# A change to a kernel

A Trainium2 kernel in Tile. Each change is traced through the code before it is run; then its result is given, and at the end why.

## The inputs

From the reference program:

~~~python
D_MODEL = 1024
BATCH = 1
SEQ = 256
DEPTH = 2
HEAD_DIM = 64
N_MOBA_HEADS = 8
N_FOX_HEADS = 8
N_ATTN_HEADS = N_MOBA_HEADS + N_FOX_HEADS
ATTN_WIDTH = N_ATTN_HEADS * HEAD_DIM
ROPE_DIMS = HEAD_DIM // 4
ROPE_THETA = 500000.0
MOBA_BLOCK = 256
MOBA_TOPK = 3
MOBA_QCHUNK = 64
FOX_QBLOCK = 128
FOX_BIAS_MEAN = 2.0
D_RNN = 1280
N_RNN_BLOCKS = 10
RNN_BLOCK_W = D_RNN // N_RNN_BLOCKS
CONV_WIDTH = 4
RG_C = 8.0
D_FF = 2816
N_EXPERTS = 8
TOP_K = 2
D_EXPERT = 3584
MOE_BLOCK = 256
N_EVEN_LAYERS = (DEPTH + 1) // 2
N_ODD_LAYERS = DEPTH // 2
NORM_EPS = 1e-6
kernel_name = "hybrid_moba_fox_rglru_moe"
~~~

The reference program's inputs, by name, type and shape:

~~~text
x: float32 [1, 256, 1024]
c: float32 [1, 1024]
w_ada: float32 [2, 1024, 6144]
b_ada: float32 [2, 6144]
norm_g: float32 [2, 4, 1024]
attn_w_in: float32 [1, 1024, 3080]
fox_b_f: float32 [1, 8]
attn_w_out: float32 [1, 1024, 1024]
ffn_w_gate: float32 [1, 1024, 2816]
ffn_w_up: float32 [1, 1024, 2816]
ffn_w_down: float32 [1, 2816, 1024]
lru_w_in: float32 [1, 1024, 2560]
lru_conv_w: float32 [1, 4, 1280]
lru_conv_b: float32 [1, 1280]
lru_w_a: float32 [1, 10, 128, 128]
lru_b_a: float32 [1, 1280]
lru_w_x: float32 [1, 10, 128, 128]
lru_b_x: float32 [1, 1280]
lru_lambda: float32 [1, 1280]
lru_w_out: float32 [1, 1280, 1024]
moe_w_router: float32 [1, 1024, 8]
moe_b_router: float32 [1, 8]
moe_w_gate: float32 [1, 8, 1024, 3584]
moe_w_up: float32 [1, 8, 1024, 3584]
moe_w_down: float32 [1, 8, 3584, 1024]
~~~

## The kernel

This version passes the check below. Parts that the changes do not touch are left out, as marked.

~~~python
from contextlib import ExitStack
import concourse.bass as bass
import concourse.tile as tile
from concourse.bass import ds
from concourse import mybir
from concourse._compat import with_exitstack
F32 = mybir.dt.float32
F32R = mybir.dt.float32r
BF16 = mybir.dt.bfloat16
U32 = mybir.dt.uint32
I32 = mybir.dt.int32
AF = mybir.ActivationFunctionType
ALU = mybir.AluOpType
AX = mybir.AxisListType
PSUM = bass.MemoryType.PSUM
P = 128
D = 1024
S = 256
KT = 8
EPS = 1e-6
NEG = -1.0e30
N_RNN = 10
N_EXP = 8
N_CH = 7
SUB = 1024
NRAW = 8
NHL = 5
SM_SPEC = [
# ... lines 29 to 33 left out
SM = {}
# ... lines 35 to 38 left out
SM_COLS = _o
CAPS = [256, 128, 128, 64, 64, 64, 64]
MOE_ORDER = [(u, c) for u in (0, 2, 3) for c in range(N_CH)]
# ... lines 42 to 45 left out
def unit_order(chunks):
    out, prev = [], None
    for u, c in chunks:
        out += [(u, c, 0), (u, c, 1)]
        if prev:
            out.append((*prev, 2))
        prev = (u, c)
    return out + [(*prev, 2)]
def dense_plan():
    def ada(layer, s):
        return [("ada", layer, s, j) for j in range(KT)]
    def mix(main, fill):
        out, nf = [], len(fill) // 2
        nm = len(main) // 2
        done = 0
        for i in range(nm):
            out += main[2 * i:2 * i + 2]
            want = min(nf, -(-(i + 1) * nf * 6 // (nm * 5)))
            while done < want:
                out += fill[2 * done:2 * done + 2]
                done += 1
        return out + fill[2 * done:]
    plan = ada(0, 1) + ada(0, 0)
    att = [("v", h, i) for h in range(2) for i in range(4)]
# ... lines 70 to 88 left out
    plan += mix(lru[:10], ada(1, 5)) + lru[10:]
    assert len(plan) % 2 == 0
    return plan
@with_exitstack
def trunk_kernel(ctx, tc, xin, cbc, sm_d, at_d, wd, wm, out, stage=9):
    nc = tc.nc
    ctx.enter_context(tc.manual_schedule())
    V, A, T, G, SY = nc.vector, nc.scalar, nc.tensor, nc.gpsimd, nc.sync
    const = ctx.enter_context(tc.tile_pool(name="const", bufs=1))
    raws = ctx.enter_context(tc.tile_pool(name="raws", bufs=NRAW))
    hl = ctx.enter_context(tc.tile_pool(name="hl", bufs=NHL))
    tmp = ctx.enter_context(tc.tile_pool(name="tmp", bufs=2))
    ps = ctx.enter_context(tc.tile_pool(name="ps", bufs=1, space=PSUM))
    def bank(tag, bufs=1, dt=F32, shape=(P, 512)):
        return ps.tile(list(shape), dt, name=tag, tag=tag, bufs=bufs)
    def wbank():
        return bank("B", 4)
    x = const.tile([P, 2, D], F32, name="x")
    sm = const.tile([P, SM_COLS], F32, name="sm")
    pd = ExitStack()
    poolD = pd.enter_context(tc.tile_pool(name="poolD", bufs=1))
    cond = poolD.tile([P, D], F32, name="cond")
    SY.dma_start(cond, cbc)
    modc = const.tile([P, 96], F32, name="modc")
    mhalf = const.tile([P, 2], F32, name="mhalf")
    G.memset(mhalf, -0.5)
    def C(name):
        o, w = SM[name]
        return sm[:, o:o + w]
    ident = C("ident")
    A.activation(cond, cond, AF.Silu)
    class Stream:
        def __init__(s, pages, kinds):
            s.pages, s.kinds = pages, kinds
            s.dma_at = 0
            s.at = 0
            s.raw = {}
            s.ready = []
            s.held = 0
        def load(s, n=NRAW):
            while s.dma_at < len(s.pages) and s.dma_at < s.at // 2 + n:
                t = raws.tile([P, 2 * SUB], F32, name="raw")
                src = s.pages[s.dma_at]()
                SY.dma_start(t, src if len(src.shape) == 2 else src.rearrange("a p c -> p (a c)"))
                s.raw[s.dma_at] = t
                s.dma_at += 1
        def step(s):
            s.load()
            kind = s.kinds[s.at]
            src = s.raw[s.at // 2][:, (s.at % 2) * SUB:(s.at % 2 + 1) * SUB]
            s.at += 1
            if kind[0] == "ada":
                _, layer, which, j = kind
                col = layer * 48 + which * 8 + j
                V.tensor_tensor_reduce(src, src, cond, 1.0, 0.0, op0=ALU.mult, op1=ALU.add,
                                       accum_out=modc[:, col:col + 1])
            elif kind[0] != "pad":
                hi = hl.tile([P, SUB], F32R, name="whi")
                lo = hl.tile([P, SUB], F32R, name="wlo")
                A.activation(hi, src, AF.Copy)
                V.tensor_tensor(lo, src, hi.bitcast(F32), op=ALU.subtract)
                s.ready.append((hi, lo, kind))
        def fill(s, cap=NHL):
            s.load()
            while s.at < len(s.kinds):
                k = s.kinds[s.at][0]
                if len(s.ready) + s.held >= cap and (k not in ("ada", "pad") or cap < NHL):
                    break
                s.step()
            s.load()
        def next(s, want=None):
            if not s.ready:
                s.fill(s.held + 1)
            hi, lo, kind = s.ready.pop(0)
            assert want is None or kind[0] == want, (kind, want)
            s.held += 1
            return hi, lo, kind
        def done(s, n=1):
            s.held -= n
            s.fill()
    plan = dense_plan()
    n_dense = wd.shape[0]
    assert n_dense == len(plan) // 2
    pages = [lambda i=i: wd[i] for i in range(n_dense)]
    kinds = list(plan)
    regs = {}
    def ranked(r, i):
        def get():
            if r not in regs:
                regs[r] = SY.value_load(regs["perm"][0:1, r:r + 1], min_val=0, max_val=N_EXP - 1)
            return wm[ds(regs[r], 1), i]
        return get
# ... lines 181 to 186 left out
    ws = Stream(pages, kinds)
    def mods(layer, which):
        o = layer * 48 + which * 8
        return modc[:, o:o + 8], C("ada_b")[:, o:o + 8]
    def norm_g(layer, i):
        o = (layer * 4 + i) * 8
        return C("norm_g")[:, o:o + 8]
    def pre_mod(layer, sc, sh, gi):
        a = const.tile([P, 8], F32, name="modA", bufs=2)
        b = const.tile([P, 8], F32, name="modB", bufs=2)
        m, bias = mods(layer, sc)
        V.scalar_tensor_tensor(a, m, 1.0, bias, op0=ALU.add, op1=ALU.add)
        V.tensor_tensor(a, a, norm_g(layer, gi), op=ALU.mult)
        m, bias = mods(layer, sh)
        V.tensor_tensor(b, m, bias, op=ALU.add)
        return a, b
    grow = const.tile([P, D], F32, name="grow")
    def gate_rows(layer, which, gi):
        g = tmp.tile([P, 8], F32, name="gcol")
        m, bias = mods(layer, which)
        V.tensor_tensor(g, m, bias, op=ALU.add)
        V.tensor_tensor(g, g, norm_g(layer, gi), op=ALU.mult)
        for h in range(2):
            b = wbank()
            for k in range(4):
                T.matmul(b[:, k * P:(k + 1) * P], g[:, h * 4 + k:h * 4 + k + 1].to_broadcast([P, P]),
                         ident, start=True, stop=True)
            A.activation(grow[:, h * 512:(h + 1) * 512], b, AF.Copy)
    def rstd(parts):
        v = tmp.tile([P, 1], F32, name="var", bufs=4)
        V.scalar_tensor_tensor(v, parts[:, 0:1], EPS, parts[:, 1:2], op0=ALU.add, op1=ALU.add)
        r = tmp.tile([P, 1], F32, name="rstd", bufs=4)
        G.tensor_tensor(r, v, mhalf[:, 0:1], op=ALU.pow)
        return r
    def sumsq(src_halves):
        parts = tmp.tile([P, 2], F32, name="parts", bufs=4)
        for h in range(2):
            sq = tmp.tile([P, 512], BF16, name="sq", bufs=1)
            A.activation(sq, src_halves[h], AF.Square, scale=1.0 / 32, accum_out=parts[:, h:h + 1])
        return parts
    def new_xs():
        return const.tile([P, 2, D], F32, name="xs", tag="xs", bufs=1)
    def pre_norm(tt, xs):
        r = rstd(sumsq([x[:, tt, :512], x[:, tt, 512:]]))
        for h in range(2):
            c = slice(h * 512, (h + 1) * 512)
            V.tensor_scalar(xs[:, tt, c], x[:, tt, c], r, None, op0=ALU.mult)
    def post_norm(tt, y):
        r = rstd(sumsq(y))
        yg = tmp.tile([P, D], F32, name="yg", bufs=1)
        for h in range(2):
            V.tensor_tensor(yg[:, h * 512:(h + 1) * 512], y[h], grow[:, h * 512:(h + 1) * 512],
                            op=ALU.mult)
        for h in range(2):
            c = slice(h * 512, (h + 1) * 512)
            V.scalar_tensor_tensor(x[:, tt, c], yg[:, c], r, x[:, tt, c], op0=ALU.mult, op1=ALU.add)
    def transposes(xs, tt, banks):
        for k in range(KT):
            T.transpose(banks[k // 2][:, (k % 2) * 256 + tt * P:(k % 2) * 256 + (tt + 1) * P],
                        xs[:, tt, k * P:(k + 1) * P], ident)
    def split(hi, lo, v32, act=False):
        if act:
            A.activation(hi, v32, AF.Copy)
        else:
            V.tensor_copy(hi, v32)
        V.tensor_tensor(lo, v32, hi.bitcast(F32), op=ALU.subtract)
    def make_hT(banks, a, b, pool, lo=True, fill=False):
        h32 = None if lo else pool.tile([P, KT, S], F32, name="h32", bufs=1)
        hi = pool.tile([P, KT, S], F32R, name="hThi", tag="hThi", bufs=1) if lo else None
        lw = pool.tile([P, KT, S], F32R, name="hTlo", tag="hTlo", bufs=1) if lo else None
        for k in range(KT):
            v32 = pool.tile([P, S], F32, name="v32", bufs=2) if lo else h32[:, k]
            A.activation(v32, banks[k // 2][:, (k % 2) * 256:(k % 2) * 256 + 256], AF.Identity,
                         scale=a[:, k:k + 1], bias=b[:, k:k + 1])
            if lo:
                split(hi[:, k], lw[:, k], v32)
            if fill and k % 2:
                ws.fill(k // 2 + 1)
        return h32, hi, lw
    def mm3(o, lh, ll, rh, rl, start, stop):
        T.matmul(o, lh, rh, start=start, stop=False)
        T.matmul(o, lh, rl, start=False, stop=False)
        T.matmul(o, ll, rh, start=False, stop=stop)
    def wstat(o, w, hi, lo):
        wh, wl, _ = w
        for k in range(KT):
            c = slice(k * P, (k + 1) * P)
            mm3(o, wh[:, c], wl[:, c], hi[:, k], lo[:, k], k == 0, k == KT - 1)
    def y_banks():
        return [[bank("y0"), bank("y1")], [bank("t", 2), bank("t", 2)]]
    def down(Y, tt, yh, yl, w, start, stop):
        for h in range(2):
            c = slice(h * 512, (h + 1) * 512)
            mm3(Y[tt][h], yh, yl, w[0][:, c], w[1][:, c], start, stop)
    def finish(Y, last, nxt):
        banks = None
        xs = new_xs() if nxt else None
        for tt in range(2):
            for i, (w, yh, yl, st) in enumerate(last):
                down(Y, tt, yh(tt), yl(tt), w, st, i == len(last) - 1)
            if tt == 1:
                ws.done(len(last))
            post_norm(tt, Y[tt])
            if nxt:
                pre_norm(tt, xs)
        if nxt:
            banks = [wbank() for _ in range(4)]
            for tt in range(2):
                transposes(xs, tt, banks)
        return banks, xs
    def store():
        SY.dma_start(out.rearrange("(t p) d -> p t d", p=P), x)
    pa = ExitStack()
    poolA = pa.enter_context(tc.tile_pool(name="poolA", bufs=1))
    qk32 = {}
    for j in range(8):
        for kind in "qk":
            qk32[kind, j] = poolA.tile([P, S], F32, name=f"{kind}32_{j}")
    vhi = poolA.tile([P, 2, D], F32R, name="vhi")
    vlo = poolA.tile([P, 2, D], F32R, name="vlo")
    id8 = poolA.tile([8, 8], F32R, name="id8")
    c8h = poolA.tile([8, S], F32R, name="c8h")
    c8l = poolA.tile([8, S], F32R, name="c8l")
    pb = ExitStack()
    poolH = pb.enter_context(tc.tile_pool(name="poolH", bufs=1))
    at = poolH.tile([P, 640], F32, name="at")
    cosT, sinT, rot = at[:, 0:256], at[:, 256:512], at[:, 512:640]
    ws.load(2)
    SY.dma_start(x, xin.rearrange("(t p) d -> p t d", p=P))
    ws.load(4)
    SY.dma_start(sm, sm_d)
    ws.load()
    xs = new_xs()
    banks = [wbank() for _ in range(4)]
    for tt in range(2):
        pre_norm(tt, xs)
        transposes(xs, tt, banks)
    wf_hi = poolH.tile([P, 64], F32R, name="wf_hi")
    wf_lo = poolH.tile([P, 64], F32R, name="wf_lo")
    split(wf_hi, wf_lo, C("wf"))
    V.tensor_copy(id8, ident[:8, :8])
    for i in range(16):
        ws.step()
    ma, mb = pre_mod(0, 1, 0, 0)
    ws.load()
    SY.dma_start(at, at_d)
    _, hi, lo = make_hT(banks, ma, mb, poolH, fill=True)
    ws.fill()
    for h in range(2):
        vb = [bank("y0"), bank("y1")] if h == 0 else [bank("t", 2), bank("t", 2)]
        for i in range(4):
            w = ws.next("v")
            for kk in range(2):
                k = 2 * i + kk
                c = slice(kk * 512, kk * 512 + 512)
                for tt in range(2):
                    t = slice(tt * P, tt * P + P)
                    mm3(vb[tt], hi[:, k, t], lo[:, k, t], w[0][:, c], w[1][:, c], k == 0, k == 7)
            ws.done()
        for tt in range(2):
            c = slice(h * 512, h * 512 + 512)
            A.activation(vhi[:, tt, c], vb[tt], AF.Copy)
            V.tensor_tensor(vlo[:, tt, c], vb[tt], vhi[:, tt, c].bitcast(F32), op=ALU.subtract)
    fb = wbank()
    for k in range(KT):
        c = slice(k * 8, k * 8 + 8)
        mm3(fb[:8, :S], wf_hi[:, c], wf_lo[:, c], hi[:, k], lo[:, k], k == 0, k == 7)
    z = poolH.tile([8, S], F32, name="fz")
    A.activation(z, fb[:8, :S], AF.Identity, bias=C("bf")[:8])
    za = poolH.tile([8, S], F32, name="fza")
    V.scalar_tensor_tensor(za, z, -1.0, z, op0=ALU.mult, op1=ALU.max)
    A.activation(za, za, AF.Exp, scale=-1.0)
    A.activation(za, za, AF.Ln, bias=1.0)
    V.scalar_tensor_tensor(z, z, 0.0, za, op0=ALU.min, op1=ALU.subtract)
    V.tensor_scalar(z, z, -8.0, None, op0=ALU.mult)
    ones8 = poolH.tile([8, S], F32, name="ones8")
    V.memset(ones8, 1.0)
    V.tensor_tensor_scan(za, ones8, z, 0.0, op0=ALU.mult, op1=ALU.add)
    split(c8h, c8l, za)
    def rope_tail(kind, j, rb):
        q32 = qk32[kind, j]
        t2 = poolH.tile([P, S], F32, name="rt2", bufs=2)
        V.tensor_tensor(t2, rb[:, :S], sinT, op=ALU.mult)
        G.tensor_tensor(q32, q32, cosT, op=ALU.mult)
        V.tensor_tensor(q32, t2, q32, op=ALU.add)
    pend = None
    for i in range(16):
        w = ws.next()
        kind, j = w[2]
        b = wbank()
        wstat(b[:, :S], w, hi, lo)
        ws.done()
        if pend:
            rb = wbank()
            T.matmul(rb[:, :S], rot, qk32[pend], start=True, stop=True)
            rope_tail(*pend, rb)
            pend = None
        A.activation(qk32[kind, j], b[:, :S], AF.Copy)
        if j < 4:
            pend = (kind, j)
    pb.close()
    pb = ExitStack()
    poolB = pb.enter_context(tc.tile_pool(name="poolB", bufs=1))
    gate_rows(0, 2, 1)
    mask = C("mask")
    pts = []
    for i in range(2):
        ph = poolB.tile([P, 512], F32R, name=f"pth{i}")
        pl = poolB.tile([P, 512], F32R, name=f"ptl{i}")
        V.memset(ph[:, 384:512].bitcast(F32), 0.0)
        V.memset(pl[:, 384:512].bitcast(F32), 0.0)
        pts.append((ph, pl))
    def halves(p):
        sp = []
        for kind in "qk":
            a = poolB.tile([P, S], F32R, name=kind + "hi", bufs=2)
            b = poolB.tile([P, S], F32R, name=kind + "lo", bufs=2)
            split(a, b, qk32[kind, p], True)
            sp += [a, b]
        return sp
    def scores(p, sp):
        qh, ql, kh, kl = sp
        mx = poolB.tile([P, 4], F32, name="mx", bufs=2)
        res = []
        for hh in range(2):
            r = slice(hh * 64, hh * 64 + 64)
            sb = wbank()
            for tt in range(2):
                t = slice(tt * P, tt * P + P)
                o = sb[:, tt * S:(tt + 1) * S]
                if p >= 4:
                    head = (p - 4) * 2 + hh
                    one = id8[:, head:head + 1].to_broadcast([8, P])
                    T.matmul(o, one, c8h, start=True, stop=False)
                    T.matmul(o, one, c8l, start=False, stop=False)
                mm3(o, qh[r, t], ql[r, t], kh[r], kl[r], p < 4, True)
            pr = poolB.tile([P, 384], F32, name="pr", bufs=4)
            V.tensor_tensor_reduce(pr[:, :P], sb[:, :P], mask[:, P:], 1.0, -3.0e38, op0=ALU.add,
                                   op1=ALU.max, accum_out=mx[:, hh * 2:hh * 2 + 1])
            V.tensor_tensor_reduce(pr[:, P:], sb[:, S:], mask, 1.0, -3.0e38, op0=ALU.add, op1=ALU.max,
                                   accum_out=mx[:, hh * 2 + 1:hh * 2 + 2])
            res.append(pr)
        V.tensor_scalar(mx, mx, -0.125, None, op0=ALU.mult)
        return res, mx
    def exps(res, mx):
        sums = poolB.tile([P, 4], F32, name="sums", bufs=2)
        for hh in range(2):
            for tt in range(2):
                c = slice(0, P) if tt == 0 else slice(P, 384)
                j = hh * 2 + tt
                A.activation(res[hh][:, c], res[hh][:, c], AF.Exp, scale=0.125, bias=mx[:, j:j + 1],
                             accum_out=sums[:, j:j + 1])
        return sums
    def norms(res, sums):
        V.reciprocal(sums, sums)
        for hh in range(2):
            for tt in range(2):
                c = slice(0, P) if tt == 0 else slice(P, 384)
                r = sums[:, hh * 2 + tt:hh * 2 + tt + 1]
                if tt:
                    V.tensor_scalar(res[hh][:, c], res[hh][:, c], r, None, op0=ALU.mult)
                else:
                    A.activation(res[hh][:, c], res[hh][:, c], AF.Copy, scale=r)
    def turn(p, res):
        for hh in range(2):
            pr = res[hh]
            b = wbank()
            T.transpose(b[:, 0:P], pr[:, P:2 * P], ident)
            T.transpose(b[:, P:2 * P], pr[:, 0:P], ident)
            T.transpose(b[:, 2 * P:3 * P], pr[:, 2 * P:3 * P], ident)
            ph, pl = pts[hh]
            A.activation(ph[:, :384], b[:, :384], AF.Copy)
            V.tensor_tensor(pl[:, :384], b[:, :384], ph[:, :384].bitcast(F32), op=ALU.subtract)
    def heads_out(p):
        b = wbank()
        c = slice(p * P, p * P + P)
        for hh in range(2):
            ph, pl = pts[hh]
            for kt in range(2):
                t = slice(kt * 256, kt * 256 + 256)
                mm3(b[:, hh * 256:hh * 256 + 256], vhi[:, kt, c], vlo[:, kt, c], ph[:, t], pl[:, t],
                    kt == 0, kt == 1)
        oh = poolB.tile([P, S], F32R, name="oh", bufs=2)
        ol = poolB.tile([P, S], F32R, name="ol", bufs=2)
        for hh in range(2):
            r = slice(hh * 64, hh * 64 + 64)
            src = b[r, hh * 256:hh * 256 + 256]
            A.activation(oh[r], src, AF.Copy)
            V.tensor_tensor(ol[r], src, oh[r].bitcast(F32), op=ALU.subtract)
        return oh, ol
    Y = y_banks()
    def o_of(t):
        return lambda tt: t[:, (1 - tt) * P:(2 - tt) * P]
    probs, outs = {}, {}
    sp = halves(0)
    for p in range(10):
        if p < 8:
            res, mx = scores(p, sp)
        if 0 <= p - 1 < 8:
            turn(p - 1, probs.pop(p - 1))
        if p < 8:
            sums = exps(res, mx)
            if p < 7:
                sp = halves(p + 1)
            norms(res, sums)
            probs[p] = res
        if 0 <= p - 2 < 7:
            w = ws.next("wo")
            oh, ol = outs.pop(p - 2)
            for tt in range(2):
                down(Y, tt, o_of(oh)(tt), o_of(ol)(tt), w, p == 2, False)
        if 0 <= p - 1 < 8:
            outs[p - 1] = heads_out(p - 1)
        if 0 <= p - 2 < 7:
            ws.done()
    w = ws.next("wo")
    oh, ol = outs.pop(7)
    ma, mb = pre_mod(0, 4, 3, 2)
    banks, _ = finish(Y, [(w, o_of(oh), o_of(ol), False)], stage > 1)
    if stage == 1:
        store()
        pb.close(); pa.close(); pd.close()
        return
    pb.close()
    pa.close()
    pa = ExitStack()
    poolH = pa.enter_context(tc.tile_pool(name="poolF", bufs=1))
    _, hi, lo = make_hT(banks, ma, mb, poolH)
    Y = y_banks()
    for c in range(6):
        n = 4 if c < 5 else 2
        bs = [wbank() for _ in range(n)]
        acts = []
        for j in range(n):
            w = ws.next("fg")
            wstat(bs[j][:, :S], w, hi, lo)
            ws.done()
        for j in range(n):
            w = ws.next("fu")
            wstat(bs[j][:, S:], w, hi, lo)
            ws.done()
            sg = poolH.tile([P, S], F32, name="sg", bufs=2)
            A.activation(sg, bs[j][:, :S], AF.Silu)
            a32 = poolH.tile([P, S], F32, name="a32", bufs=2)
            V.tensor_tensor(a32, sg, bs[j][:, S:], op=ALU.mult)
            ah = poolH.tile([P, S], F32R, name="ah", bufs=5)
            al = poolH.tile([P, S], F32R, name="al", bufs=5)
            split(ah, al, a32, True)
            acts.append((ah, al))
        def part(t):
            return lambda tt: t[:, tt * P:(tt + 1) * P]
        if c == 4:
            gate_rows(0, 5, 3)
        if c < 5:
            for j in range(n):
                w = ws.next("fd")
                for tt in range(2):
                    down(Y, tt, part(acts[j][0])(tt), part(acts[j][1])(tt), w, c == 0 and j == 0, False)
                ws.done()
        else:
            last = []
            for j in range(n):
                last.append((ws.next("fd"), part(acts[j][0]), part(acts[j][1]), False))
            ma, mb = pre_mod(1, 1, 0, 0)
            banks, _ = finish(Y, last, stage > 2)
    if stage == 2:
        store()
        pa.close(); pd.close()
        return
    pa.close()
    pa = ExitStack()
    poolR = pa.enter_context(tc.tile_pool(name="poolR", bufs=1))
    _, hi, lo = make_hT(banks, ma, mb, poolR)
    lam = C("lam")
    s8 = poolR.tile([P, N_RNN], F32, name="s8")
    s4 = poolR.tile([P, N_RNN], F32, name="s4")
    e1 = poolR.tile([P, N_RNN], F32, name="e1")
    e2 = poolR.tile([P, N_RNN], F32, name="e2")
    e3 = poolR.tile([P, N_RNN], F32, name="e3")
    msk = poolR.tile([P, N_RNN], F32, name="msk")
    V.scalar_tensor_tensor(e1, lam, -1.0, lam, op0=ALU.mult, op1=ALU.max)
    A.activation(e1, e1, AF.Exp, scale=-1.0)
    V.tensor_scalar(e2, e1, 1.0, None, op0=ALU.add)
    A.activation(s8, e2, AF.Ln)
    V.tensor_scalar(e2, e2, -1.0, None, op0=ALU.add)
    V.tensor_scalar(msk, e2, 0.0, None, op0=ALU.is_equal)
    V.tensor_tensor(e3, e2, msk, op=ALU.add)
    V.reciprocal(e3, e3)
    V.tensor_tensor(s8, s8, e1, op=ALU.mult)
    V.tensor_tensor(s8, s8, e3, op=ALU.mult)
    V.tensor_tensor(e1, e1, msk, op=ALU.mult)
    V.tensor_tensor(s8, s8, e1, op=ALU.add)
    V.tensor_scalar(e2, lam, -1.0, 0.0, op0=ALU.mult, op1=ALU.max)
    V.tensor_tensor(s8, s8, e2, op=ALU.add)
    V.tensor_scalar(s4, s8, 4.0, None, op0=ALU.mult)
    V.tensor_scalar(s8, s8, -8.0, None, op0=ALU.mult)
    conv = poolR.tile([P, N_RNN, S], F32, name="conv")
    rg = poolR.tile([P, N_RNN, S], F32, name="rg", tag="rg")
    aa = poolR.tile([P, N_RNN, S], F32, name="aa")
    ge = poolR.tile([P, N_RNN, S], F32, name="ge")
    cw, cb_ = C("conv_w"), C("conv_b")
    axw, yts = [], []
    for n in range(N_RNN):
        w = ws.next("lg")
        if n % 2 == 0:
            b = wbank()
        wstat(b[:, (n % 2) * S:(n % 2 + 1) * S], w, hi, lo)
        ws.done()
        if n % 2:
            A.activation(ge[:, n - 1:n + 1], b.rearrange("p (a b) -> p a b", a=2), AF.Gelu_apprx_tanh)
    def conv_step(n, b):
        u = b[:, :S]
        cv = conv[:, n]
        A.activation(cv, u, AF.Identity, scale=cw[:, 30 + n:31 + n], bias=cb_[:, n:n + 1])
        for j in (2, 1, 0):
            sft = 3 - j
            V.scalar_tensor_tensor(cv[:, sft:], u[:, :S - sft], cw[:, j * 10 + n:j * 10 + n + 1], cv[:, sft:],
                                   op0=ALU.mult, op1=ALU.add)
        ch = poolR.tile([P, S], F32R, name="ch", bufs=2)
        cl = poolR.tile([P, S], F32R, name="cl", bufs=2)
        split(ch, cl, cv, True)
        return ch, cl
    def gates_step(n, ch, cl):
        w = axw[n // 4]
        b = wbank()
        for g in range(2):
            c = slice((n % 4) * 256 + g * P, (n % 4) * 256 + g * P + P)
            mm3(b[:, g * S:(g + 1) * S], w[0][:, c], w[1][:, c], ch, cl, True, True)
        A.activation(rg[:, n], b[:, :S], AF.Sigmoid, bias=C("rb_a")[:, n:n + 1])
        ig = poolR.tile([P, S], F32, name="ig", bufs=2)
        A.activation(ig, b[:, S:], AF.Sigmoid, bias=C("rb_x")[:, n:n + 1])
        V.tensor_tensor(conv[:, n], conv[:, n], ig, op=ALU.mult)
        if n in (3, 7, 9):
            ws.done()
    def decay(a, z):
        for n in range(a, z):
            A.activation(aa[:, n], rg[:, n], AF.Exp, scale=s8[:, n:n + 1])
        for n in range(a, z):
            A.activation(rg[:, n], rg[:, n], AF.Tanh, scale=s4[:, n:n + 1])
        A.activation(rg[:, a:z], rg[:, a:z], AF.Sqrt)
    ys = []
    def recur(n):
        if not ys:
            ys.append(poolR.tile([P, 8, S], F32R, name="yh", tag="hThi"))
            ys.append(poolR.tile([P, 8, S], F32R, name="yl", tag="hTlo"))
        V.scalar_tensor_tensor(rg[:, n], aa[:, n], 1.0, rg[:, n], op0=ALU.add, op1=ALU.mult)
        V.tensor_tensor(rg[:, n], rg[:, n], conv[:, n], op=ALU.mult)
        V.tensor_tensor_scan(conv[:, n], aa[:, n], rg[:, n], 0.0, op0=ALU.mult, op1=ALU.add)
        V.tensor_tensor(conv[:, n], conv[:, n], ge[:, n], op=ALU.mult)
        split(ys[0][:, n % 8], ys[1][:, n % 8], conv[:, n], True)
    pend = []
    for n in range(N_RNN):
        if n in (2, 6):
            axw.append(ws.next("ax"))
        w = ws.next("lu")
        b = wbank()
        wstat(b[:, :S], w, hi, lo)
        ws.done()
        if len(pend) == 2:
            gates_step(*pend.pop(0))
        if n == 7:
            decay(0, 6)
        ch, cl = conv_step(n, b)
        pend.append((n, ch, cl))
    axw.append(ws.next("ax"))
    while pend:
        gates_step(*pend.pop(0))
    decay(6, 10)
    recur(0)
    recur(1)
    Y = y_banks()
    gate_rows(1, 2, 1)
    last = []
    for n in range(N_RNN):
        w = ws.next("lo")
        yh, yl = ys[0][:, n % 8], ys[1][:, n % 8]
        def part(t):
            return lambda tt: t[:, tt * P:(tt + 1) * P]
        if n < 8:
            for tt in range(2):
                down(Y, tt, part(yh)(tt), part(yl)(tt), w, n == 0, False)
            if n == 0:
                for q in range(2, 8):
                    recur(q)
            else:
                if n < 3:
                    recur(n + 7)
            ws.done()
        else:
            last.append((w, part(yh), part(yl), False))
    ma, mb = pre_mod(1, 4, 3, 2)
    banks, xs = finish(Y, last, stage > 3)
    if stage == 3:
        store()
        pa.close()
        pd.close()
        return
    pa.close()
    pd.close()
    pa = ExitStack()
    poolM = pa.enter_context(tc.tile_pool(name="poolM", bufs=1))
    xsp = [poolM.tile([P, 2, D], F32R, name=n, tag=n) for n in ("xhi", "xlo")]
    p1 = poolM.tile([P, 2, 8], F32, name="p1")
    wt = poolM.tile([P, 2, 8], F32, name="wt")
    iota, iota8 = C("iota"), C("iota8")
    h32 = poolM.tile([P, KT, S], F32, name="h32", tag="h32", bufs=1)
    for k in range(KT):
        src = banks[k // 2][:, (k % 2) * 256:(k % 2) * 256 + 256]
        if k % 2:
            A.activation(h32[:, k], src, AF.Identity, scale=ma[:, k:k + 1], bias=mb[:, k:k + 1])
        else:
            V.tensor_scalar(h32[:, k], src, ma[:, k:k + 1], mb[:, k:k + 1], op0=ALU.mult, op1=ALU.add)
    lb = wbank()
    wr = C("router")
    for tt in range(2):
        for k in range(KT):
            T.matmul(lb[:, tt * 8:tt * 8 + 8], h32[:, k, tt * P:(tt + 1) * P], wr[:, k * 8:k * 8 + 8],
                     start=k == 0, stop=k == KT - 1)
    for tt in range(2):
        A.activation(xsp[0][:, tt], xs[:, tt], AF.Copy)
    lg = poolM.tile([P, 2, 8], F32, name="lg")
    m8 = poolM.tile([P, 2, 8], F32, name="m8")
    ix = poolM.tile([P, 2, 8], U32, name="ix")
    ixf = poolM.tile([P, 2, 8], F32, name="ixf")
    g2 = poolM.tile([P, 2, 2], F32, name="g2")
    oh0 = poolM.tile([P, 2, 8], F32, name="oh0")
    sel = poolM.tile([P, 2, 8], F32, name="sel")
    one = poolM.tile([P, 1], F32, name="one")
    V.memset(one, 1.0)
    ones = one.to_broadcast([P, P])
    for tt in range(2):
        V.tensor_tensor(lg[:, tt], lb[:, tt * 8:tt * 8 + 8], C("router_b"), op=ALU.add)
        V.max(m8[:, tt], lg[:, tt])
        V.max_index(ix[:, tt], m8[:, tt], lg[:, tt])
    V.tensor_copy(ixf, ix)
    for tt in range(2):
        V.tensor_scalar(oh0[:, tt], iota8, ixf[:, tt, 0:1], None, op0=ALU.is_equal)
        V.tensor_scalar(wt[:, tt], iota8, ixf[:, tt, 1:2], None, op0=ALU.is_equal)
    V.tensor_tensor(sel, oh0, wt, op=ALU.add)
    rb = wbank()
    T.matmul(rb[:, 0:8], C("utri"), sel[:, 0], start=True, stop=True)
# ... lines 728 to 733 left out
    def column(t, e):
        return lambda tt: t[:, tt, e:e + 1]
    def gather(items, cols):
        pp = poolM.tile([P, 2, 256], F32R, name="pp", tag="pp", bufs=1)
# ... lines 738 to 747 left out
        for i in cols:
            if items[i][1] == 64:
                if len(res) % 2 == 0:
                    xc2 = poolM.tile([P, 2, KT, P], F32R, name="xTc", tag="xTc" if res else "h32", bufs=1)
                xc = xc2[:, len(res) % 2]
                res.append((xc[:, :, 0:64], xc[:, :, 64:128], xc))
            else:
                xh = poolM.tile([P, KT, P], F32R, name="xTh", bufs=2)
                xl = poolM.tile([P, KT, P], F32R, name="xTl", bufs=2)
                res.append((xh, xl, None))
        for k in range(KT):
            if k % 2 == 0:
                b = bank("t", 2)
            c = slice(k * P, (k + 1) * P)
            ob = b[:, (k % 2) * 256:(k % 2) * 256 + 256]
            for tt in range(2):
                T.matmul(ob, xsp[0][:, tt, c], pp[:, tt], start=tt == 0, stop=False)
                T.matmul(ob, xsp[1][:, tt, c], pp[:, tt], start=False, stop=tt == 1)
            if k % 2:
                for q in (k - 1, k):
                    v32 = poolM.tile([P, S], F32, name="v32", bufs=2)
# ... lines 769 to 773 left out
    def mm2(o, both, rh, rl, start, stop):
        if not stop:
            T.matmul(o, both, rh, start=start, stop=False)
        T.matmul(o[:64], both[:, :64], rl, start=False, stop=False)
        if stop:
            T.matmul(o, both, rh, start=False, stop=True)
    class Unit:
        def __init__(s, rank, weight, kind, base=0):
            s.rank, s.weight, s.kind, s.base = rank, weight, kind, base
            s.wide, s.packed = kind == "A", kind == "C"
            s.tiles = 2 if s.wide else 1
            s.pt = []
        def maps(s):
            for i in range(s.tiles):
                m = poolM.tile([P, 2, P], F32, name="map", tag="v32", bufs=2)
                src = C("iota2") if s.packed else iota
                for tt in range(2):
                    V.tensor_scalar(m[:, tt], src, float(s.base + i * P), s.rank(tt), op0=ALU.add,
                                    op1=ALU.is_equal)
                b = bank("t", 2)
                for tt in range(2):
                    T.transpose(b[:, tt * P:(tt + 1) * P], m[:, tt], ident)
                pt = poolM.tile([P, S], F32R, name="PT", bufs=4)
                A.activation(pt, b[:, :S], AF.Copy)
                s.pt.append(pt)
        def proj(s, ws_, banks_, kind):
            for i in range(4):
                w = ws_.next(kind)
                for t in range(s.tiles):
                    b = banks_[t]
                    xh, xl, xc = s.x[t]
                    for kk in range(2):
                        k = 2 * i + kk
                        c = slice(kk * 512, kk * 512 + 512)
                        if s.packed:
                            mm2(b, xc[:, k], w[0][:, c], w[1][:, c], k == 0, k == KT - 1)
                        else:
                            mm3(b, xh[:, k], xl[:, k], w[0][:, c], w[1][:, c], k == 0, k == KT - 1)
                ws_.done()
        def act(s, gb, ub):
            if s.packed:
                g = poolM.tile([P, 512], F32, name="sg", bufs=2)
                u = poolM.tile([P, 512], F32, name="sg", bufs=2)
# ... lines 817 to 820 left out
            for t in range(s.tiles):
                g = poolM.tile([P, 512], F32, name="sg", bufs=2)
# ... lines 823 to 826 left out
        def turn(s, a):
            if s.packed:
                b = bank("t", 2)
                for q in range(2):
                    for j in range(4):
                        T.matmul(b[:, q * 256 + j * 64:q * 256 + j * 64 + 64], a[q][:, j * P:(j + 1) * P],
                                 C("fold"), start=True, stop=True)
                v = poolM.tile([P, 256], F32, name="v32", bufs=2)
                A.activation(v, b[:, :256], AF.Silu)
                V.tensor_tensor(v, v, b[:, 256:], op=ALU.mult)
                hc = poolM.tile([P, 4, P], F32R, name="hTh", bufs=2)
                v3 = v.rearrange("p (j s) -> p j s", j=4)
                split(hc[:, :, :64], hc[:, :, 64:], v3, True)
                return [hc]
            res = []
            for t in range(s.tiles):
                b = bank("t", 2)
                for j in range(4):
                    T.transpose(b[:, j * P:(j + 1) * P], a[t][:, j * P:(j + 1) * P], ident)
                hh = poolM.tile([P, 512], F32R, name="hTh", bufs=2)
                hlo = poolM.tile([P, 512], F32R, name="hTl", bufs=2)
                A.activation(hh, b, AF.Copy)
                V.tensor_tensor(hlo, b, hh.bitcast(F32), op=ALU.subtract)
                res.append((hh, hlo))
            return res
        def down(s, ws_, hT, c):
            def piece(yb, w, t, j, first, last):
                for h in range(2):
                    q = slice(h * 512, h * 512 + 512)
                    if s.packed:
                        mm2(yb[h], hT[0][:, j], w[0][:, q], w[1][:, q], first, last)
                    else:
                        hh, hlo = hT[t]
                        sl = slice(j * P, (j + 1) * P)
                        mm3(yb[h], hh[:, sl], hlo[:, sl], w[0][:, q], w[1][:, q], first, last)
            if not s.wide:
                if c == 0:
                    s.yb = [bank("y0"), bank("y1")]
                for j in range(4):
                    w = ws_.next("d")
                    piece(s.yb, w, 0, j, c == 0 and j == 0, c == N_CH - 1 and j == 3)
                    ws_.done()
                return
            w4 = [ws_.next("d") for _ in range(4)]
            if c == 0:
                s.ya = poolM.tile([P, 2, D], F32, name="ya", tag="xhi")
            for t in range(2):
                yb = [wbank(), wbank()]
                for j in range(4):
                    piece(yb, w4[j], t, j, j == 0, j == 3)
                    if t:
                        ws_.done()
                for h in range(2):
                    q = slice(h * 512, h * 512 + 512)
                    if c == 0:
                        V.tensor_copy(s.ya[:, t, q], yb[h])
                    else:
                        V.tensor_tensor(s.ya[:, t, q], s.ya[:, t, q], yb[h], op=ALU.add)
        def result(s, t, h):
            return s.ya[:, t, h * 512:(h + 1) * 512] if s.wide else s.yb[h]
    class Moe:
        def __init__(s, stream, first):
            s.ws, s.first, s.prev, s.late = stream, first, None, []
        def chunk(s, u, c):
            gb = [wbank() for _ in range(u.tiles)]
            u.proj(s.ws, gb, "g")
            s.turn()
            ub = [wbank() for _ in range(u.tiles)]
            u.proj(s.ws, ub, "u")
            a = u.act(gb, ub)
            s.scatter()
            s.down()
            s.prev = [u, c, a, None]
        def turn(s):
            if s.prev:
                s.prev[3] = s.prev[0].turn(s.prev[2])
        def down(s):
            if s.prev is None:
                return
            u, c, _, hT = s.prev
            u.down(s.ws, hT, c)
            s.prev = None
            if c == N_CH - 1:
                s.late = [(u, t, h) for t in range(u.tiles) for h in range(2)]
        def scatter(s):
            for u, t, h in s.late:
                q = slice(h * 512, h * 512 + 512)
                yh = poolM.tile([P, 512], F32R, name="yh", bufs=1)
                yl = poolM.tile([P, 512], F32R, name="yl", tag="pp", bufs=1)
                src = u.result(t, h)
                A.activation(yh, src, AF.Copy)
                V.tensor_tensor(yl, src, yh.bitcast(F32), op=ALU.subtract)
                for tt in range(2):
                    b = bank("t", 2)
                    r = slice(tt * P, (tt + 1) * P)
                    T.matmul(b, u.pt[t][:, r], yh, start=True, stop=False)
                    T.matmul(b, u.pt[t][:, r], yl, start=False, stop=True)
                    if s.first:
                        V.tensor_scalar(acc[:, tt, q], b, u.weight(tt), None, op0=ALU.mult)
# ... lines 926 to 931 left out
        def flush(s):
            s.turn()
            s.scatter()
            s.down()
            s.scatter()
    for tt in range(2):
# ... lines 938 to 945 left out
    for tt in range(2):
        V.tensor_scalar(wt[:, tt], wt[:, tt], g2[:, tt, 1:2], None, op0=ALU.mult)
        V.scalar_tensor_tensor(wt[:, tt], oh0[:, tt], g2[:, tt, 0:1], wt[:, tt], op0=ALU.mult, op1=ALU.add)
    cnts = poolM.tile([P, 8], F32, name="cnts")
    srt = poolM.tile([P, 8], F32, name="srt")
    perm = poolM.tile([P, 8], U32, name="perm")
    permf = poolM.tile([P, 8], F32, name="permf")
    permi = poolM.tile([P, 8], I32, name="permi")
# ... lines 954 to 961 left out
    over = poolM.tile([P, 1], F32, name="over")
    overi = poolM.tile([P, 1], I32, name="overi")
# ... lines 964 to 967 left out
    ohr = poolM.tile([P, 7, 8], F32, name="ohr")
    pr = poolM.tile([P, 2, 7], F32, name="pr")
    wtr = poolM.tile([P, 2, 7], F32, name="wtr")
    jk = poolM.tile([P, 8], F32, name="jk")
    for r in range(7):
        V.tensor_scalar(ohr[:, r], iota8, permf[:, r:r + 1], None, op0=ALU.is_equal)
        for tt in range(2):
            for src, dst in ((p1, pr), (wt, wtr)):
                V.tensor_tensor_reduce(jk, src[:, tt], ohr[:, r], 1.0, 0.0, op0=ALU.mult, op1=ALU.add,
                                       accum_out=dst[:, tt, r:r + 1])
    regs["perm"] = permi
    acc = const.tile([P, 2, D], F32, name="acc", tag="xs", bufs=1)
    moe = Moe(ws, True)
    units = [unit0] + [Unit(column(pr, r), column(wtr, r), "ABBCCCC"[r]) for r in range(7)]
    def quad():
        return [(column(pr, r), 64, 0) for r in range(3, 7)]
# ... lines 984 to 1008 left out
    with tc.If(flag > 0):
        capv = poolM.tile([P, 8], F32, name="capv")
        ctr = poolM.tile([P, 1], F32, name="ctr")
        tt8 = poolM.tile([P, 8], F32, name="tt8")
# ... lines 1013 to 1016 left out
        for tt in range(2):
            V.tensor_tensor(p1[:, tt], p1[:, tt], capv, op=ALU.subtract)
        V.memset(ctr, 0.0)
        ro = poolM.tile([P, 2, 2], F32, name="ro")
        zero = poolM.tile([P, 2, 1], F32, name="zero")
        V.memset(zero, 0.0)
        xsp[:] = [poolM.tile([P, 2, D], F32R, name=n, tag=n) for n in ("xhi", "xlo")]
        for tt in range(2):
            r = rstd(sumsq([x[:, tt, :512], x[:, tt, 512:]]))
            for h in range(2):
                q = slice(h * 512, (h + 1) * 512)
                z = poolM.tile([P, 512], F32, name="sg", bufs=2)
                V.tensor_scalar(z, x[:, tt, q], r, None, op0=ALU.mult)
                split(xsp[0][:, tt, q], xsp[1][:, tt, q], z, True)
        with tc.For_i(0, N_EXP) as e:
            V.tensor_scalar(tt8, iota8, ctr, None, op0=ALU.is_equal)
            V.tensor_scalar(ctr, ctr, 1.0, None, op0=ALU.add)
            for tt in range(2):
                for q, src in ((0, p1), (1, wt)):
                    V.tensor_tensor_reduce(jk, src[:, tt], tt8, 1.0, 0.0, op0=ALU.mult, op1=ALU.add,
                                           accum_out=ro[:, tt, q:q + 1])
            un = Unit(column(ro, 0), column(ro, 1), "B")
# ... lines 1039 to 1050 left out
    for tt in range(2):
# ... lines 1052 to 1054 left out
def dense_pieces(i):
# ... lines 1056 to 1064 left out
    def ks(w, j):
        return w[:, j * P:(j + 1) * P].reshape(KT, P, P).transpose(1, 0, 2).reshape(P, SUB)
    def rows(w, j):
        return w[j * P:(j + 1) * P]
# ... lines 1069 to 1099 left out
    plan = dense_plan()
    out = np.empty((len(plan) // 2, P, 2, SUB), lin.dtype)
    for n, kind in enumerate(plan):
        out[n // 2, :, n % 2] = piece(kind)
    return out.reshape(len(plan) // 2, P, 2 * SUB)
def layout(i):
    import numpy as np
    f = np.float32
    def cols(a):
        a = np.asarray(a)
        return a.reshape(-1, P).T
    sm = np.zeros((P, SM_COLS), f)
    def put(name, v):
        o, w = SM[name]
        sm[:v.shape[0], o:o + w] = v
# ... lines 1115 to 1135 left out
    at = np.zeros((P, 640), f)
# ... lines 1137 to 1140 left out
    at[:, 0:256] = 1.0
    for hh in range(2):
        for d in range(half):
            for o, sg in ((0, -1.0), (half, 1.0)):
                r = hh * 64 + o + d
                at[r, 0:256] = cos[:, d]
                at[r, 256:512] = sin[:, d]
                src = hh * 64 + (half - o) + d
                at[src, 512 + r] = sg
    mg = i["moe_w_gate"][0].reshape(8, 4, 2, P, N_CH, 512)
    mu = i["moe_w_up"][0].reshape(8, 4, 2, P, N_CH, 512)
    md = i["moe_w_down"][0].reshape(8, N_CH, 2, 2, P, D)
    wm = np.empty((8, N_CH, 3, 2, P, 2, SUB), f)
    for n, w in enumerate((mg, mu)):
        t = w.transpose(0, 4, 1, 3, 2, 5).reshape(8, N_CH, 2, 2, P, SUB)
        wm[:, :, n] = t.transpose(0, 1, 2, 4, 3, 5)
# ... lines 1157 to 1163 left out
_INS = ["x", "c", "sm", "at", "wd", "wm"]
def kernel(**inputs):
# ... lines 1166 to 1171 left out
    for name in _INS:
        a = laid[name]
        arrays[f"in_{name}_dram"] = a
        args.append(nc.dram_tensor(f"in_{name}_dram", a.shape, mybir.dt.from_np(a.dtype),
                                   kind="ExternalInput").ap())
    args.append(nc.dram_tensor("out_0_dram", (S, D), F32, kind="ExternalOutput").ap())
# ... lines 1178 to 1182 left out
~~~

## The check

Each version is built for the chip and then run in the instruction-level simulator with its race detector on. The run must end, and the outputs must be finite and agree with the reference within bounds. A version can fail by a data race, a semaphore race, a deadlock, NaN or inf, wrong values, a read of memory that it has not written, or a refusal by the build. The simulator fills memory that was never written with NaN and refuses most reads of bytes that still belong to an earlier tile. Tile gives a tile its slot at its first write; tiles of one tag take their slots in the order in which the code first writes them, while other ready work may be reordered; a deadlock over slots is found when the kernel is built.

## Change 1, to the kernel above

~~~diff
--- before.py
+++ after.py
@@ -282,13 +282,14 @@
         banks = None
         xs = new_xs() if nxt else None
         for tt in range(2):
-            for i, (w, yh, yl, st) in enumerate(last):
-                down(Y, tt, yh(tt), yl(tt), w, st, i == len(last) - 1)
-            if tt == 1:
-                ws.done(len(last))
+            for h in range(2):
+                c = slice(h * 512, (h + 1) * 512)
+                for i, (w, yh, yl, st) in enumerate(last):
+                    mm3(Y[tt][h], yh(tt), yl(tt), w[0][:, c], w[1][:, c], st, i == len(last) - 1)
             post_norm(tt, Y[tt])
             if nxt:
                 pre_norm(tt, xs)
+        ws.done(len(last))
         if nxt:
             banks = [wbank() for _ in range(4)]
             for tt in range(2):
@@ -346,6 +347,7 @@
         for tt in range(2):
             c = slice(h * 512, h * 512 + 512)
             A.activation(vhi[:, tt, c], vb[tt], AF.Copy)
+        for tt in range(2):
             V.tensor_tensor(vlo[:, tt, c], vb[tt], vhi[:, tt, c].bitcast(F32), op=ALU.subtract)
     fb = wbank()
     for k in range(KT):
@@ -375,13 +377,13 @@
         kind, j = w[2]
         b = wbank()
         wstat(b[:, :S], w, hi, lo)
-        ws.done()
         if pend:
             rb = wbank()
             T.matmul(rb[:, :S], rot, qk32[pend], start=True, stop=True)
             rope_tail(*pend, rb)
             pend = None
         A.activation(qk32[kind, j], b[:, :S], AF.Copy)
+        ws.done()
         if j < 4:
             pend = (kind, j)
     pb.close()
@@ -472,6 +474,9 @@
             r = slice(hh * 64, hh * 64 + 64)
             src = b[r, hh * 256:hh * 256 + 256]
             A.activation(oh[r], src, AF.Copy)
+        for hh in range(2):
+            r = slice(hh * 64, hh * 64 + 64)
+            src = b[r, hh * 256:hh * 256 + 256]
             V.tensor_tensor(ol[r], src, oh[r].bitcast(F32), op=ALU.subtract)
         return oh, ol
     Y = y_banks()
@@ -484,6 +489,8 @@
             res, mx = scores(p, sp)
         if 0 <= p - 1 < 8:
             turn(p - 1, probs.pop(p - 1))
+        if p > 2:
+            ws.done()
         if p < 8:
             sums = exps(res, mx)
             if p < 7:
@@ -497,8 +504,7 @@
                 down(Y, tt, o_of(oh)(tt), o_of(ol)(tt), w, p == 2, False)
         if 0 <= p - 1 < 8:
             outs[p - 1] = heads_out(p - 1)
-        if 0 <= p - 2 < 7:
-            ws.done()
+    ws.done()
     w = ws.next("wo")
     oh, ol = outs.pop(7)
     ma, mb = pre_mod(0, 4, 3, 2)
@@ -524,7 +530,6 @@
         for j in range(n):
             w = ws.next("fu")
             wstat(bs[j][:, S:], w, hi, lo)
-            ws.done()
             sg = poolH.tile([P, S], F32, name="sg", bufs=2)
             A.activation(sg, bs[j][:, :S], AF.Silu)
             a32 = poolH.tile([P, S], F32, name="a32", bufs=2)
@@ -533,6 +538,7 @@
             al = poolH.tile([P, S], F32R, name="al", bufs=5)
             split(ah, al, a32, True)
             acts.append((ah, al))
+            ws.done()
         def part(t):
             return lambda tt: t[:, tt * P:(tt + 1) * P]
         if c == 4:
@@ -591,9 +597,9 @@
         if n % 2 == 0:
             b = wbank()
         wstat(b[:, (n % 2) * S:(n % 2 + 1) * S], w, hi, lo)
-        ws.done()
         if n % 2:
             A.activation(ge[:, n - 1:n + 1], b.rearrange("p (a b) -> p a b", a=2), AF.Gelu_apprx_tanh)
+        ws.done()
     def conv_step(n, b):
         u = b[:, :S]
         cv = conv[:, n]
@@ -641,12 +647,12 @@
         w = ws.next("lu")
         b = wbank()
         wstat(b[:, :S], w, hi, lo)
-        ws.done()
         if len(pend) == 2:
             gates_step(*pend.pop(0))
+        ch, cl = conv_step(n, b)
+        ws.done()
         if n == 7:
             decay(0, 6)
-        ch, cl = conv_step(n, b)
         pend.append((n, ch, cl))
     axw.append(ws.next("ax"))
     while pend:
~~~

### Trace

1. The hunks, in order.
   - `finish`: the `down` calls become a loop with `h` outside and `last` inside. `ws.done(len(last))` moves from before the second `post_norm` to after both norms. Touches Y banks (y0, y1, t, t) and tags whi/wlo.
   - V section: the two `vhi` copies are issued before the two `vlo` subtracts.
   - Q/K loop: `ws.done()` moves below the rope and the copy out.
   - `heads_out`: both `oh` copies come before both `ol` subtracts.
   - Attention loop: `ws.done()` under `0 <= p - 2 < 7` is replaced by `if p > 2: ws.done()` after `turn`, plus one `ws.done()` after the loop.
   - FFN "fu", "lg" and "lu" loops: `ws.done()` moves later. In "lu", `conv_step` also moves ahead of `decay`.

2. `finish` matmuls. For tt=0 and h=0 the group is every `last` entry into `Y[0][0]`, then h=1 into `Y[0][1]`. Flags are `st` (False in every printed caller) and `i == len(last) - 1`. Each bank still gets the same products in the same order, and only the interleaving of two different banks changes. Slice `c` equals the one in `down`. The order closes here; the moved `done` is taken up in step 8.

3. V section. Does the second loop use a stale `c`? `c = slice(h * 512, h * 512 + 512)` does not depend on tt, so the leftover value is correct for both. `vb[tt]` and `vhi[:, tt, c]` are written before the subtract reads them. Closed.

4. `heads_out`. `r` and `src` are recomputed in the second loop: hh=0 gives rows 0-63 and columns 0-255, hh=1 gives rows 64-127 and columns 256-511. `oh[r]` is already written. Closed.

5. Q/K, "fu", "lg" and "lu". Each iteration still has one `next` and one `done`. In "lu", is `decay(0, 6)` disturbed? At n=7, `gates_step` for entry 5 has already run, so `rg[:, 0:6]` is ready, and `conv_step(7)` writes `conv[:, 7]` only. Taken alone, these moves just delay refills and keep the balance.

6. Attention loop: do `done` calls match `next` calls? Before it, the V loop and the 16 Q/K trips each pair one with one, so `held` is 0 at entry.
   - `ws.next("wo")` runs under `0 <= p - 2 < 7`, that is p = 2..8: seven calls.
   - The old `done` ran at p = 2..8: seven.
   - The new `if p > 2` with `range(10)` runs at p = 3..9: seven.
   - First trips: p=2 takes a weight, `held` = 1; p=3 does `done`, 0, then `next`, 1. Middle: p=6 goes 1, 0, 1. Last: p=8 ends at 1, and p=9 does `done`, giving 0 with no `next`.
   - The `ws.done()` after the loop then makes `held` = -1.
   
   The eighth "wo" weight is released by `finish`, which does `done(1)`. The total is nine releases for eight weights. No assertion guards `held`, and nothing later restores it.

7. What does -1 do? `fill` stops a weight step on `len(s.ready) + s.held >= cap`, with cap NHL = 5. At p=9 `held` is 0 and `ready` holds 5. After the extra `done`, 5 - 1 = 4 < 5, so `step` creates a sixth `whi` and a sixth `wlo`, although `hl` has `bufs=NHL` = 5 slots per tag. "ada" and "pad" entries use no slot and do not stop the loop. The sixth tile's first write, `A.activation(hi, src, AF.Copy)`, must await the last reader of the oldest live tile. That tile is the eighth "wo", not yet taken. Is this already a cycle? Its readers are the matmuls in `finish` for both tt. They need `oh`/`ol` from `heads_out(7)` at p=8 and the open Y banks, all earlier work. PE can run them without later ScalarE work, so this first excess only waits.

8. Next excess. `next("wo")` brings `held` to 0 with `ready` = 5 (six live tiles). At the end of `finish`, `ws.done(1)` makes it -1 and another weight is stepped, so `ready` = 6. The oldest is the first "fg", since the FFN loop starts with `ws.next("fg")`. The sixth `hi` copy on ScalarE waits for that "fg" tile's slot, which its readers free: `wstat(bs[0][:, :S], w, hi, lo)`.
   - That `wstat` reads `hi[:, k]` and `lo[:, k]` from `make_hT`, called after `finish`.
   - `make_hT` first issues `A.activation(v32, banks[...], AF.Identity, ...)` on ScalarE, then `split` on VectorE.
   - Those activations stand behind the waiting `A.activation(hi, src, AF.Copy)`. The Trainium skill's PSUM page states that ScalarE's queue is strict FIFO.
   
   The cycle: the ScalarE copy waits for the "fg" matmuls, these wait for `hi`, and `hi` waits for ScalarE activations behind the copy. Could another slot free instead? All five slots belong to unread tiles in `ready` (fg0 onward), each read only after `make_hT`. No.

9. Could the scheduler lift the `make_hT` activations past the blocked copy? The kernel enters `tc.manual_schedule()`, which points to code order on each engine. General slot scheduling may move other ready work, so some doubt remains. The same pattern returns later. After `gates_step(9)`'s `done`, six "lo" tiles are wanted, and the sixth copy waits for the first "lo" matmul. That matmul needs `recur(0)`, whose `split(..., True)` is ScalarE work issued afterwards.

10. Would a data fault appear instead? The sixth tile gets no storage until a slot is released, so a live weight is not overwritten. The values of `hi` and `lo` are unaffected by the count.

11. Weighing. Reordered matmuls, split loops and the delayed paired releases all close. The unbalanced `ws.done()` after the attention loop is certain from the printed loop bounds. It asks for six live weight pairs in five slots, and at the `finish`/`make_hT` boundary the request closes a cycle through ScalarE. A slot deadlock, most likely found at build, is forecast; the doubt is whether scheduling can hoist work past the blocked copy.

Verdict before the run: it deadlocks (chance of passing: 8 in 100).

### Result

The version deadlocked.

~~~text
DeadlockException: Deadlock detected!
Tile raw_1887 (needed by I-1888, InstDMACopy from kernel.py::132) is waiting for a slot of tag 'raw' (without tag= or offset=, a tile's tag is its name) of pool 'raws' (bufs=8); all of that tag's slots are held by raw_1315, raw_1319, raw_1323, raw_1515, raw_1707, raw_1711, raw_1805, raw_1809.
Tile whi_1883 (needed by I-1885, InstActivation from kernel.py::148) is waiting for a slot of tag 'whi' (without tag= or offset=, a tile's tag is its name) of pool 'hl' (bufs=5); all of that tag's slots are held by whi_1608, whi_1703, whi_1766, whi_1801, whi_1811.
If the tiles on a line above must be live at the same time, raise bufs= for their tag or give some of them another tag.
  line 1184, in kernel: with tile.TileContext(nc) as tc:
~~~

## Trying a fix

Steps 6 to 8 found this fault: the lone `ws.done()` after the attention loop. Tile whi_1883 is likely the copy stepped by the `done` in `finish`, with the five slots held by whi_1608 through whi_1811; raw_1887 is a refill blocked in the same stall.

~~~diff
--- before.py
+++ after.py
@@ -505,5 +505,4 @@
         if 0 <= p - 1 < 8:
             outs[p - 1] = heads_out(p - 1)
-    ws.done()
     w = ws.next("wo")
     oh, ol = outs.pop(7)
~~~

Seven `done` calls at p = 3..9 now match seven `next` calls at p = 2..8, and `finish` releases the eighth weight, so `held` returns to 0 and five pairs stay within `bufs=5`. The other moved releases stay paired, and every `pre_mod` and `gate_rows` call sees the same stream position as before the change, so no `modc` column should be read unwritten. No tile is added. A small risk remains from left-out lines. Chance of passing: 95 in 100.

The patched version passed the check.

The run confirms that the counts balance again and that the other hunks hold together; it tests none of them alone, and the patched version was not run on a chip. The patch cures the fault, adds no order, and gives up only the surplus line, so the delayed releases stay. Another place to mend is the guard: `if 2 < p < 9:` with the lone `ws.done()` kept also gives seven releases.

## Why change 1 failed

The rule is in the code: `held` stands for the weights taken and not yet released, and `fill` compares `len(s.ready) + s.held` with a cap of `NHL`, while `hl` has `bufs=NHL` slots per tag. Once `held` falls below that number, `fill` can ask for more live pairs than there are slots; a `held` that is too high only limits the prefetch. Before the change, one condition, `0 <= p - 2 < 7`, guarded both the `next` and the `done` of the loop, so the two counts could not drift apart.

On a chip. The build stops while the instructions are being ordered, so no program exists and nothing reaches a chip.

The trace in hindsight. The forecast was right, by the right cause. Step 6 decided it and step 8 found the likely place of the cycle. Step 5 says `conv_step(7)` "writes `conv[:, 7]` only", but it also writes the `ch` and `cl` tiles, which is harmless here. Its "one `next` and one `done`" is also too simple for "lu": at n = 2 and 6 that loop takes an "ax" weight as well, which `gates_step` releases, so the balance still holds. The result settles the doubt in step 9: no scheduling removed the deadlock, though the message does not name the place in the code where the cycle closes. Step 9's later cycle at "lo" rests on plan lines left out, and the failing build does not show it separately; the patched version keeps `held` balanced, so it lacks that excess.

To carry over. When release calls of a prefetch stream are moved across a loop, count takes and releases over the loop, its tail and the callee that follows. A surplus release leaves the counter too low, here negative, and lets prefetch ask for more live tiles than the pool has slots. That deadlocks where the reader that would free a slot depends on work queued behind the waiting write in an order that `tc.manual_schedule()` fixes, as here; in step 7 the reader does not, and the write only waits.
